# A change to a kernel

A Trainium2 kernel in raw Bass. Each change is traced through the code before it is run; then its result is given, and at the end why.

## The inputs

From the reference program:

~~~python
D_MODEL = 2048
BATCH = 1
SEQ = 256
DEPTH = 2
D_MIX = D_MODEL
D_POOL = D_MIX // 2
POOL_WINDOWS = (2, 4, 8, 16)
N_POOL_GROUPS = len(POOL_WINDOWS)
POOL_C = D_POOL // N_POOL_GROUPS
N_HEADS = 8
NOPE_DIM = 128
ROPE_DIM = 64
V_DIM = 128
D_ATT = N_HEADS * V_DIM
Q_LORA = D_MODEL // 4
KV_LORA = D_MODEL // 4
ROPE_THETA = 10000.0
Q_BLOCK = 128
D_IN = D_POOL + Q_LORA + KV_LORA + ROPE_DIM
D_FF = 5632
CONV_W = 3
PLE_DIM = 256
EPS = 1e-6
kernel_name = 'hybrid_pool_mla_convffn_ple'
_drawn_inputs = setup_inputs
def setup_inputs(seed: int = 0) -> dict:
    key = jax.random.key(seed)
    ks = jax.random.split(key, 24)
    f32 = jnp.float32
    def nrm(k, shape, fan_in):
        return jax.random.normal(k, shape, f32) * (fan_in ** -0.5)
    def gain(k, shape):
        return 1.0 + 0.02 * jax.random.normal(k, shape, f32)
    return {
        'x': jax.random.normal(ks[0], (BATCH, SEQ, D_MODEL), f32),
        'p': jax.random.normal(ks[1], (DEPTH, BATCH, SEQ, PLE_DIM), f32),
        'positions': jnp.broadcast_to(jnp.arange(SEQ, dtype=jnp.int32), (BATCH, SEQ)),
        'norm_mix_g': gain(ks[2], (DEPTH, D_MODEL)),
        'w_in': nrm(ks[3], (DEPTH, D_MODEL, D_IN), D_MODEL),
        'pool_w': nrm(ks[4], (DEPTH, N_POOL_GROUPS, POOL_C, POOL_C), POOL_C),
        'pool_scale': gain(ks[5], (DEPTH, D_POOL)),
        'q_norm_g': gain(ks[6], (DEPTH, Q_LORA)),
        'w_uq': nrm(ks[7], (DEPTH, Q_LORA, N_HEADS * (NOPE_DIM + ROPE_DIM)), Q_LORA),
        'kv_norm_g': gain(ks[8], (DEPTH, KV_LORA)),
        'w_ukv': nrm(ks[9], (DEPTH, KV_LORA, N_HEADS * (NOPE_DIM + V_DIM)), KV_LORA),
        'w_out': nrm(ks[10], (DEPTH, D_MIX, D_MODEL), D_MIX),
        'norm_ffn_g': gain(ks[11], (DEPTH, D_MODEL)),
        'w_up': nrm(ks[12], (DEPTH, D_MODEL, 2 * D_FF), D_MODEL),
        'conv_w': nrm(ks[13], (DEPTH, CONV_W, D_FF), CONV_W),
        'conv_b': 0.01 * jax.random.normal(ks[14], (DEPTH, D_FF), f32),
        'w_down': nrm(ks[15], (DEPTH, D_FF, D_MODEL), D_FF),
        'norm_ple_g': gain(ks[16], (DEPTH, D_MODEL)),
        'w_ple': nrm(ks[17], (DEPTH, PLE_DIM, D_MODEL), PLE_DIM),
        'w_ple_gate': nrm(ks[18], (DEPTH, D_MODEL, D_MODEL), D_MODEL),
        'final_norm_g': gain(ks[19], (D_MODEL,)),
    }
def setup_inputs(seed=0):
    import zlib
    import numpy as np
    out = dict(_drawn_inputs(seed))
    spreads = {}
    factors = {'norm_mix_g': 3.844,
     'pool_scale': 3.944,
     'q_norm_g': 8.0,
     'kv_norm_g': 8.0,
     'norm_ffn_g': 3.499,
     'conv_b': 8.0,
     'norm_ple_g': 8.0,
     'final_norm_g': 2.917}
    for name, (base, spread) in spreads.items():
        noise = np.random.default_rng([zlib.crc32(name.encode()), seed]).standard_normal(out[name].shape)
        drawn = base * np.exp(spread * noise) if base else spread * noise
        out[name] = __import__('jax').numpy.asarray(drawn.astype(out[name].dtype))
    for name, factor in factors.items():
        out[name] = (out[name] * factor).astype(out[name].dtype)
    return out
~~~

## The kernel

This version passes the check below. Parts that the changes do not touch are left out, as marked.

~~~python
from contextlib import ExitStack
import numpy as np
import concourse.bass as bass
from concourse import mybir
P = 128
F32 = mybir.dt.float32
F32R = mybir.dt.float32r
I32 = mybir.dt.int32
ACT = mybir.ActivationFunctionType
ALU = mybir.AluOpType
POOL_WINDOWS = (2, 4, 8, 16)
HEADS, NOPE, ROPE, VDIM = 8, 128, 64, 128
# ... lines 13 to 90 left out
def build(nc, x, p, positions, norm_mix_g, w_in, pool_w, pool_scale, q_norm_g, w_uq, kv_norm_g, w_ukv,
          w_out, norm_ffn_g, w_up, conv_w, conv_b, w_down, norm_ple_g, w_ple, w_ple_gate, final_norm_g, out):
    L, D, _ = w_in.shape
# ... lines 94 to 100 left out
    N_BLK, UNITS, KT = plan["n_blk"], plan["units"], plan["kt"]
    CH, BL, JB = plan["chunk"], plan["block"], plan["job"]
    CHUNKS, BLOCKS, JOBS = plan["chunks"], plan["blocks"], plan["jobs"]
    LKT = LORA // P
    PKT = D_POOL // P
# ... lines 106 to 112 left out
    SCALE = float(NOPE + ROPE) ** -0.5
# ... lines 114 to 132 left out
    POOL_S = 3 * KT
    FKT = D_FF // P
    TAP = [POOL_S + PKT + t * FKT for t in range(3)]
    BIAS = TAP[2] + FKT
    G_Q = BIAS + FKT
# ... lines 138 to 140 left out
    with ExitStack() as ctx:
        def sb(name, shape, dt=F32, scope=ctx):
            return scope.enter_context(nc.sbuf_tensor(name, shape, dt))
        def sem(name):
            return ctx.enter_context(nc.semaphore(name))
# ... lines 146 to 181 left out
        prm = prm_all[:, L, :]
# ... lines 183 to 217 left out
        with ExitStack() as scope:
            gate_f = sb("gate_f", [P, 4, S], scope=scope)
            up_f = sb("up_f", [P, 4, S], scope=scope)
            conv = sb("conv", [P, 4, S], scope=scope)
# ... lines 222 to 243 left out
        w_used = sem("w_used")
        pair_ready = sem("pair_ready")
        acc_free = [sem(f"acc_free{i}") for i in range(2)]
        t_ready = sem("t_ready")
        t_done = sem("t_done")
        x_landed = [sem(f"x_landed{i}") for i in range(N_BLK)]
        mix_landed = sem("mix_landed")
        rows_landed = sem("rows_landed")
        conv_landed = sem("conv_landed")
        lat_landed = sem("lat_landed")
        pos_landed = sem("pos_landed")
        p_landed = sem("p_landed")
        fin_landed = sem("fin_landed")
        stored = sem("stored")
        pool_setup = sem("pool_setup")
        dve_setup = sem("dve_setup")
        act_setup = sem("act_setup")
        prm_t = sem("prm_t")
        prm_ready = sem("prm_ready")
        h_ready = sem("h_ready")
        sq_done = sem("sq_done")
        sq_lat_done = sem("sq_lat_done")
        rstd_step = sem("rstd_step")
        rstd_done = sem("rstd_done")
        lat_norm = sem("lat_norm")
        hT_hi = sem("hT_hi")
        lat_hi = sem("lat_hi")
        kr_out = sem("kr_out")
        kr_step = sem("kr_step")
        kr_hi = sem("kr_hi")
        u_lo = sem("u_lo")
        win_step = sem("win_step")
        diff_done = sem("diff_done")
        diff_hi = sem("diff_hi")
        diff_lo = sem("diff_lo")
        qr_step = sem("qr_step")
        qr_hi = sem("qr_hi")
        qk_hi = sem("qk_hi")
        v_hi = sem("v_hi")
        ypool_hi = sem("ypool_hi")
        s_ready = sem("s_ready")
        e_done = sem("e_done")
        p_rec = sem("p_rec")
        p_norm = sem("p_norm")
        s_sum = sem("s_sum")
        pt_hi = sem("pt_hi")
        y_hi = sem("y_hi")
        rows_wide = sem("rows_wide")
        rows_done = sem("rows_done")
        gate_step = sem("gate_step")
        up_done = sem("up_done")
# ... lines 295 to 300 stand in the diff
        g_hi = sem("g_hi")
        g_lo = sem("g_lo")
        p_hi = sem("p_hi")
        ple_step = sem("ple_step")
        fin_done = sem("fin_done")
        fin_gained = sem("fin_gained")
        fin_wide = sem("fin_wide")
        fin_step = sem("fin_step")
        fin_last = sem("fin_last")
        first_rows = sem("first_rows")
        h_part = sem("h_part")
        corners_zero = sem("corners_zero")
        corner_folded = sem("corner_folded")
        h_kept = sem("h_kept")
        s_step = sem("s_step")
        s_split_hi = sem("s_split_hi")
        s_split_lo = sem("s_split_lo")
        t_made = sem("t_made")
        staged = sem("staged")
        added = sem("added")
        stage_free = sem("stage_free")
        stage_seen = sem("stage_seen")
        sums = ((corner_b[:, 0], corner_b[:, 1], corner_b[:, 2], corner_b[:, 3]),
                (corner_3[:, 0], corner_3[:, 1], corner_3[:, 2], corner_4[:, :]))
        LAT_Q, LAT_KV = 0, LKT
        DIFF = 2 * LKT
        Q_T, K_T = 0, HEADS
        HJ = KT // 2
        SQ = N_BLK - 1
        STEPS = 4 + 2 + 2 + 4 + 5
        WIN_STEPS = 1 + 2 * (2 + 1) + sum(w.bit_length() for w in POOL_WINDOWS)
        def half_of(m):
            return m % HALF_SLOTS
        def span(m):
            i = m // 2 - CH["ckr"]
            n = LATE[i % len(LATE)] // 2 * LW if 0 <= i < 2 * len(LATE) else HALF
            return (m % 2) * n, n
        def block_ready(eng, l, b):
            eng.wait_ge(w_used, l * HALVES + (HALF_SLOTS + LAST[b] + 1))
        def halves_used(eng, l, m, w=None):
            base = l * HALVES if w is None else l * HALVES + w * UNIT_HALVES
            eng.wait_ge(w_used, base + (HALF_SLOTS + m + 1))
        def chunk_of(m):
            return m // 2 if m < M_DOWN else (m - EXTRA) // 2
        B11, B21, B22, T1, T3, T2, T4 = range(CORNERS)
        X_AT = (0, 1, 2, 3, 5, 8, 11, 14)
        FORM_AT = (4, 6, 7, 9, 10, 12, 13)
        X_APART, FORM_APART = tuple(range(8)), tuple(range(8, PHASE))
        T_ORDER = (T1, T3, T2, T4)
        FORM_IN = {B11: (0, 0), B21: (0, 1), B22: (1, 1), T1: (0, 0), T3: (1, 0), T2: (1, 1), T4: (0, 1)}
        Q_MIXED, X_MIXED = (3, 4), (0, 1, 2, 5)
# ... lines 352 to 374 left out
        def scalar_of(col):
            return prm[:, col:col + 1]
# ... lines 377 to 382 left out
        def _(sp):
# ... lines 384 to 414 left out
            def rows(w, l, k0, nk, cols, n):
                view = w.rearrange("l (k p) n -> l p k n", p=P)
                return view[bass.ds(l, 1), :, bass.ds(k0, nk), bass.ds(cols, n)].rearrange("l p k n -> p (l k) n")
            def square(w, l, k4, col):
                return rows(w, l, 4 * k4, 4, col, BLK), CHUNK, BLK
            def heads_cols(w, l, width, k0, nk, c0, n):
                view = w.rearrange("l (p k) (h c) -> l p (k h) c", k=LKT, c=width)
                return view[bass.ds(l, 1), :, HEADS * k0:HEADS * (k0 + nk), c0:c0 + n].rearrange(
                    "l p k n -> p (l k) n")
            for l in range(L):
# ... lines 425 to 452 left out
                load(l, c, (pool_w[bass.ds(l, 1)].rearrange("l g (k p) n -> p (l g k) n", p=P), CHUNK, 2 * P))
# ... lines 454 to 515 left out
        def _(pool):
# ... lines 517 to 548 left out
            def factor(done, src, dst, n_terms, step0, halved=False):
                k = 0
                pool.wait_ge(rstd_done, done + 1)
                if src.shape[-1] == N_BLK and len(src.shape) == 3:
                    pool.tensor_tensor(part[:, :, :], src[:, :, 0:2], src[:, :, 2:4], ALU.add).then_inc(rstd_step, 1)
                    pool.wait_ge(rstd_step, step0 + 1)
                    pool.tensor_tensor(mean[:, :], part[:, :, 0], part[:, :, 1], ALU.add).then_inc(rstd_step, 1)
                    pool.wait_ge(rstd_step, step0 + 2)
                    k, src = 2, mean[:, :]
                pool.tensor_tensor(mean[:, :], src, consts[:, n_terms, :], ALU.mult).then_inc(rstd_step, 1)
                pool.wait_ge(rstd_step, step0 + k + 1)
                pool.tensor_tensor(mean[:, :], mean[:, :], consts[:, C_EPS, :], ALU.add).then_inc(rstd_step, 1)
                pool.wait_ge(rstd_step, step0 + k + 2)
                ins = pool.tensor_tensor(dst[:, :], mean[:, :], consts[:, C_POWER, :], ALU.pow)
                if halved:
                    ins.then_inc(rstd_step, 1)
                    pool.wait_ge(rstd_step, step0 + k + 3)
                    ins = pool.tensor_tensor(dst[:, :], dst[:, :], consts[:, C_HALF, :], ALU.mult)
# ... lines 567 to 570 left out
            for l in range(L):
# ... lines 572 to 580 left out
                pool.dma_start(p_tok[:, :, :], p_v[bass.ds(l, 1)].rearrange("l p t n -> p (l t) n")).then_inc(
# ... lines 582 to 586 left out
                def products_added(v, second):
                    p1, p7, p6, p5 = sums[second]
                    j = 2 * second
                    for k, dst in ((B11, p1), (B21, h[:, 0, j * BLK:(j + 1) * BLK]),
# ... lines 591 to 594 left out
                        pool.dma_start(dst, stage[:, k, :], accum_op=ALU.add).then_inc(added, 16)
# ... lines 596 to 608 left out
            for j in range(N_BLK - 1):
                pool.wait_ge(h_ready, 3 * N_BLK * L + 1 + j)
                cols = slice(j * BLK, (j + 1) * BLK)
                pool.tensor_tensor(h_g[:, :, cols], h[:, :, cols],
                                   fin_g[:, cols].unsqueeze(1).broadcast_to([P, TT, BLK]), ALU.mult).then_inc(
# ... lines 614 to 617 left out
            for dst, a, b, op in ((part[:, :, 0], sumsq[:, :, 0], sumsq[:, :, 1], ALU.add),
                                  (part[:, :, 1], part[:, :, 0], sumsq[:, :, 2], ALU.add),
                                  (part[:, :, 0], part[:, :, 1], consts[:, C_D, :], ALU.mult),
                                  (part[:, :, 1], part[:, :, 0], consts[:, C_EPS, :], ALU.add)):
# ... lines 622 to 629 left out
        def _(act):
# ... lines 631 to 646 left out
            def steps(l, a, b):
                for m in range(a, b):
                    if l * HALVES + m + AHEAD < L * HALVES:
                        split(l, m + AHEAD)
            act.sem_inc(sq_done, TT)
            def gained(l, job, dst, kt, gain, done):
                act.wait_ge(t_ready, turned(l, job))
                for i in range(2):
                    ins = copy(dst[0][:, kt + i, :], tps[:, job % T_BANKS, i * S:(i + 1) * S], ACT.Copy,
                               scale=scalar_of(gain + i))
# ... lines 657 to 687 left out
            def last_tanh(l, t):
# ... lines 689 to 694 left out
                copy(sg[:, 1, t, :], acc[b % 2][:, t, :], ACT.Tanh, scale=rstd["ple"][:, t:t + 1]).then_inc(
# ... lines 696 to 698 left out
            for l in range(L):
# ... lines 700 to 724 left out
                def latent(i):
                    b = BL["cq"] + 2 * i
                    block_ready(act, l, b)
                    if i == 0:
                        act.wait_ge(rstd_done, 5 * l + 2)
                        for t in range(TT):
                            copy(lat[:, i, t, :], acc[b % 2][:, t, :], ACT.Copy,
                                 scale=rstd["mix"][:, t:t + 1]).then_inc(acc_free[b % 2], 1)
                    else:
                        for t in range(TT):
                            copy(kr_in[:, t, :], acc[b % 2][:, t, KVR:LW], ACT.Copy,
                                 scale=rstd["mix"][:, t:t + 1]).then_inc(kr_out, 1)
                        for t in range(TT):
                            copy(lat[:, i, t, LW:LORA], acc[b % 2][:, t, 0:KVR], ACT.Copy,
                                 scale=rstd["mix"][:, t:t + 1]).then_inc(acc_free[b % 2], 1)
# ... lines 740 to 754 left out
                for t in range(TT):
                    copy(lat[:, 1, t, 0:LW], acc[b % 2][:, t, 0:LW], ACT.Copy,
                         scale=rstd["mix"][:, t:t + 1]).then_inc(acc_free[b % 2], 1)
# ... lines 758 to 826 left out
                def pool_rows(n):
                    b = BL["poolw"] + n
                    block_ready(act, l, b)
                    for k in range(4):
                        kt = 4 * n + k
                        copy(xb[0][:, kt, :], acc[b % 2][:, k // 2, (k % 2) * S:(k % 2 + 1) * S], ACT.Copy,
                             scale=scalar_of(POOL_S + kt)).then_inc(ypool_hi, 1)
                for i in range(HEADS + 2):
# ... lines 835 to 840 left out
                        copy(xb[0][:, PKT + i - 2, :], tps[:, JY[i - 2] % T_BANKS, 0:S], ACT.Copy).then_inc(y_hi, 1)
                    if 1 <= i <= HEADS:
                        act.wait_ge(t_ready, turned(l, JT[i - 1]))
                        copy(pt[0][:, :], tps[:, JT[i - 1] % T_BANKS, 0:3 * P], ACT.Copy).then_inc(pt_hi, 1)
                    if i < HEADS:
                        act.wait_ge(s_ready, HEADS * l + i + 1)
                        copy(prob[:, i % 2, 0:P], prob[:, i % 2, 0:P], ACT.Exp, bias=nmx[:, i % 2, 0:1],
                             scale=SCALE, accum_out=psums[:, i % 2, 0:1])
                        copy(prob[:, i % 2, P:3 * P], prob[:, i % 2, P:3 * P], ACT.Exp, bias=nmx[:, i % 2, 1:2],
                             scale=SCALE, accum_out=psums[:, i % 2, 1:2]).then_inc(e_done, 1)
                    if i == 1:
                        pool_rows(1)
                        steps(l, 50, 51)
                    elif 1 < i <= HEADS:
                        steps(l, 49 + i, 50 + i)
                def norm_job(job0, i, dst, gain):
                    gained(l, job0 + i, dst, 2 * i, gain + 2 * i, hT_hi)
                def out_job(j):
                    for i in (2 * j, 2 * j + 1):
                        norm_job(JB["ffn_norm"], i, xa, G_FFN)
                steps(l, 59, 66)
                squares(l, 0, 1)
                out_job(0)
                steps(l, 66, 70)
                squares(l, 1, 2)
                out_job(1)
                steps(l, 70, 78)
                squares(l, 2, 3)
                out_job(2)
                steps(l, 78, 86)
                squares(l, 3, 4)
                out_job(3)
                def split_u(v, n, apart):
                    at, half = raw_half(n, apart)
                    c = CH["ffn"] + 2 * (KT // 4) + at
                    m = M_UNIT + n
                    act.wait_ge(raw_landed[c % RAW_SLOTS], l * (CHUNKS // RAW_SLOTS * 16)
                                + v * (UNIT_CHUNKS // RAW_SLOTS * 16) + (c // RAW_SLOTS * 16 + 16))
                    if form_of(n, apart) in T_ORDER:
                        act.wait_ge(t_made, made(l, v, n // PHASE, T_ORDER.index(form_of(n, apart)) + 1))
                    act.wait_ge(w_used, l * HALVES + v * UNIT_HALVES + (m + 1))
                    copy(w_hi[:, half_of(m), :], raw[:, c % RAW_SLOTS, half * HALF:(half + 1) * HALF],
                         ACT.Copy).then_inc(hi_done, 1)
                def gate_low(used):
                    for k in range(2):
                        used()
                        copy(gate_f[:, 2 * k:2 * k + 2, :], acc[k][:, :, S:2 * S], ACT.Copy).then_inc(gate_lo, 1)
                def silu(u):
                    act.wait_ge(conv_done, UNITS * l + u + 1)
                    copy(gate_f[:, :, :], conv[:, :, :], ACT.Silu).then_inc(silu_done, 1)
                def up_low(u, used):
# ... lines 892 to 902 stand in the diff
                    def go(a, b):
                        for n in range(a, b):
                            split_u(v, n + AHEAD, apart)
                    def take(second, k, bank, scale=None):
                        n = PHASE * second + (FORM_APART if apart and second else FORM_AT)[k]
                        halves_used(act, l, M_UNIT + n, v)
                        if k == B11:
                            act.wait_ge(stage_free, phases(l, v, second))
                        if scale is not None:
                            copy(stage[:, k, :], bank, ACT.Copy, scale=rstd["ffn"][:, scale:scale + 1]).then_inc(staged, 1)
                            return
                        copy(stage[:, k, :], bank, ACT.Copy).then_inc(staged, 1)
                    go(0, 2)
                    up_low(u - 1, lambda: halves_used(act, l, M_UNIT - 1, v))
                    go(2, 3)
                    act.wait_ge(g_done, UNITS * l + u)
                    copy(gt[0][:, :, :], conv[:, :, :], ACT.Copy).then_inc(g_hi, 1)
                    go(3, 5)
                    act.wait_ge(s_step, 4 * (UNITS - 1) * l + 4 * v + 4)
                    copy(s_hi[:, :, :, :].rearrange("p c k s -> p (c k s)"), up_f[:, :, :].rearrange("p a s -> p (a s)"),
                         ACT.Copy).then_inc(s_split_hi, 1)
                    go(5, 7)
                    take(0, B11, tps[:, 0, :])
                    go(7, 9)
                    take(0, B21, tps[:, 1, :], 0)
                    go(9, 10)
                    take(0, B22, tps[:, 2, :], 0)
                    go(10, 12)
                    take(0, T1, tps[:, 3, :])
                    go(12, 13)
                    take(0, T3, tps[:, 0, :])
                    go(13, 15)
                    take(0, T2, tps[:, 1, :])
# ... lines 936 to 942 stand in the diff
                        take(1, B11, acc[0][:, 0, :])
                        go(22, 24)
                        take(1, B21, acc[0][:, 1, :], 0)
                        go(24, 25)
                        take(1, B22, acc[1][:, 0, :], 0)
                        go(25, 27)
                        take(1, T1, acc[1][:, 1, :])
                        go(27, 28)
                        take(1, T3, acc[0][:, 0, :])
                        go(28, 30)
                        take(1, T2, acc[0][:, 1, :])
                        take(1, T4, acc[1][:, 0, :], 1)
                        return
                    go(21, 25)
                    up_low(u, lambda: halves_used(act, l, M_UNIT + PHASE + 7, v))
                    go(25, 26)
                    take(1, B11, acc[0][:, 0, :])
                    go(26, 27)
                    take(1, B21, acc[0][:, 1, :], 0)
                    act.wait_ge(g_done, UNITS * l + UNITS)
                    copy(xa[0][:, 0:4, :], conv[:, :, :], ACT.Copy).then_inc(g_hi, 1)
                    go(27, 28)
                    take(1, B22, acc[1][:, 0, :], 0)
                    go(28, 29)
                    take(1, T1, acc[1][:, 1, :])
                    go(29, 30)
                    take(1, T3, tps[:, 0, :])
                    take(1, T2, tps[:, 1, :])
                    take(1, T4, tps[:, 2, :], 1)
                first_unit()
                with act.Fori(1, UNITS - 1) as u:
                    unit(u, u - 1, False)
                unit(UNITS - 1, UNITS - 2, True)
                d0 = M_DOWN
                def ple_job(j):
                    for i in (2 * j, 2 * j + 1):
                        norm_job(JB["ple_norm"], i, xb, G_PLE)
                steps(l, d0, d0 + 1)
                act.wait_ge(t_ready, turned(l, JB["p"]))
                copy(ppt[0][:, :, :].rearrange("p a b -> p (a b)"), tps[:, JB["p"] % T_BANKS, :], ACT.Copy).then_inc(
                    p_hi, 1)
                steps(l, d0 + 1, d0 + 3)
                e0 = d0 + 2 * N_BLK
                def pw_out(i):
                    for k in range(2):
                        b = BL["ple"] + 4 * i + k
                        if k == 0:
                            act.wait_ge(pair_ready, 5 * l + 4 + i)
                        else:
                            block_ready(act, l, b)
                        for t in range(TT):
                            copy(pw[:, i, t, k * BLK:(k + 1) * BLK], acc[b % 2][:, t, :], ACT.Copy).then_inc(
                                acc_free[b % 2], 1)
                def gate_tanh(j):
# ... lines 997 to 1003 left out
                    for t in range(TT):
                        if j == N_BLK - 1:
                            last_tanh(l, t)
                        else:
                            copy(sg[:, j % 2, t, :], acc[b % 2][:, t, :], ACT.Tanh,
                                 scale=rstd["ple"][:, t:t + 1]).then_inc(acc_free[b % 2], 1)
# ... lines 1010 to 1042 left out
            def scale_rows(t):
                act.wait_ge(rstd_done, 5 * L + 2 + t)
                act.wait_ge(fin_gained, 2)
                copy(h_g[:, t, 0:2 * BLK], h_g[:, t, 0:2 * BLK], ACT.Copy, scale=rstd["final"][:, t:t + 1]).then_inc(
# ... lines 1047 to 1059 left out
        def _(dve):
# ... lines 1061 to 1076 left out
            dve.tensor_copy(prm[:, 0:KT], acc[1][:, 0, 0:KT]).then_inc(prm_ready, 1)
# ... lines 1078 to 1086 left out
            def steps(l, a, b):
                for m in range(a, b):
                    if l * HALVES + m + AHEAD < L * HALVES:
                        split(l, m + AHEAD)
            def lo(dst, src, hi, gain=None):
                if gain is None:
                    return dve.tensor_tensor(dst, src, hi.bitcast(F32), ALU.subtract)
                return dve.scalar_tensor_tensor(dst, src, gain, hi.bitcast(F32), ALU.mult, ALU.subtract)
# ... lines 1095 to 1110 left out
            def angles():
# ... lines 1112 to 1115 left out
                for t in range(TT):
                    step(dve.tensor_scalar(ang[:, t, :], inv_freq[:, :], pos_f[:, t:t + 1], None, ALU.mult))
                after()
                for i in range(2):
                    step(dve.tensor_scalar(turns[:, i], ang[:, :, :], float(1.0 / (2.0 * np.pi)), 0.25 * i, ALU.mult,
                                           ALU.add))
                after()
                magic = 1.5 * 2.0 ** 23
                step(dve.tensor_scalar(turns[:, :], turns[:, :], magic, None, ALU.add))
# ... lines 1125 to 1130 left out
                for i in range(2):
                    step(dve.scalar_tensor_tensor(red[:, i], turns[:, i], -parts[0], ang[:, :, :], ALU.mult, ALU.add))
                after()
                for c in parts[1:]:
                    step(dve.scalar_tensor_tensor(red[:, :], turns[:, :], -c, red[:, :], ALU.mult, ALU.add))
                    after()
                step(dve.tensor_scalar(red[:, 1], red[:, 1], float(np.pi / 2), None, ALU.add))
# ... lines 1138 to 1140 left out
            def all_gains():
# ... lines 1142 to 1147 left out
                dve.tensor_copy(prm[:, KT:N_PRM], prm_all[:, 0, KT:N_PRM]).then_inc(prm_ready, 1)
            for l in range(L):
# ... lines 1150 to 1165 left out
                def latent(i):
                    dve.wait_ge(rstd_done, 5 * l + 3 + i)
                    for t in range(TT):
                        ins = dve.tensor_scalar(lat[:, i, t, :], lat[:, i, t, :],
                                                rstd[("q", "kv")[i]][:, t:t + 1], None, ALU.mult)
# ... lines 1171 to 1185 left out
                dve.tensor_tensor(o1, x1, cos[:, :, :], ALU.mult)
                dve.tensor_tensor(kr_tmp[:, 0], x2, sin[:, :, :], ALU.mult)
                dve.tensor_tensor(o2, x2, cos[:, :, :], ALU.mult)
                dve.tensor_tensor(kr_tmp[:, 1], x1, sin[:, :, :], ALU.mult).then_inc(kr_step, 1)
                dve.wait_ge(kr_step, 3 * l + 1)
                dve.tensor_tensor(o1, o1, kr_tmp[:, 0], ALU.subtract)
                dve.tensor_tensor(o2, o2, kr_tmp[:, 1], ALU.add).then_inc(kr_step, 1)
                dve.wait_ge(kr_step, 3 * l + 2)
                dve.wait_ge(rstd_done, 5 * l + 2)
                for t in range(TT):
                    dve.tensor_scalar(u_pool[1][:, t, PAD:PAD + P], ident[:, :], 0.0, rstd["mix"][:, t:t + 1], ALU.mult,
                                      ALU.add)
# ... lines 1198 to 1215 left out
                def pooled(i):
# ... lines 1217 to 1220 left out
                    for k in range(2):
# ... lines 1222 to 1228 left out
                        win_next(dve.tensor_tensor(u[:, tiles, :], bank, u[:, tiles, :], ALU.add))
# ... lines 1230 to 1234 left out
                def by_mix_row(i):
                    u = u_pool[i][:, :, PAD:PAD + S]
                    win_ready()
                    win_next(dve.tensor_tensor(u, u, mix_row[:, :].unsqueeze(1).broadcast_to([P, 4, S]), ALU.mult))
                def windows(i, k):
# ... lines 1240 to 1244 left out
                    while shift < w:
                        to = win[:, flip]
                        win_ready()
                        win_next(dve.tensor_tensor(to[:, :, PAD:PAD + S], src[:, :, PAD:PAD + S],
                                                   src[:, :, PAD - shift:PAD + S - shift], ALU.add))
# ... lines 1250 to 1252 left out
                    win_next(dve.scalar_tensor_tensor(first, first, float(w),
                                                      inv_cnt[:, 0:w].unsqueeze(1).broadcast_to([P, 2, w]), ALU.mult,
                                                      ALU.mult))
                    win_ready()
                    dve.scalar_tensor_tensor(u[:, :, PAD:PAD + S], src[:, :, PAD:PAD + S], 1.0 / w,
                                             u[:, :, PAD:PAD + S], ALU.mult, ALU.subtract).then_inc(diff_done, 1)
# ... lines 1259 to 1277 left out
                for t in range(TT):
# ... lines 1279 to 1284 left out
                    dve.tensor_tensor(o1, q1, ct, ALU.mult)
                    dve.tensor_tensor(tmp[0], q2, st, ALU.mult).then_inc(qr_step, 1)
                    dve.tensor_tensor(o2, q2, ct, ALU.mult)
                    dve.tensor_tensor(tmp[1], q1, st, ALU.mult).then_inc(acc_free[b % 2], 1)
# ... lines 1289 to 1291 left out
                    dve.tensor_tensor(o2, o2, tmp[1], ALU.add).then_inc(qr_step, 1)
# ... lines 1293 to 1342 left out
                for i in range(HEADS + 2):
                    k = i % 2
                    if i < HEADS:
# ... lines 1346 to 1348 left out
                        dve.tensor_tensor(prob[:, k, 0:P], bank[:, P:2 * P], mask[:, P:2 * P], ALU.add).then_inc(
                            s_sum, 1)
                        dve.tensor_tensor_reduce(prob[:, k, P:3 * P], bank[:, 2 * P:4 * P], mask[:, :], 1.0, MASKED,
                                                 ALU.add, ALU.max, mx[:, k, 1:2])
                        dve.wait_ge(s_sum, HEADS * l + i + 1)
                        dve.tensor_tensor_reduce(prob[:, k, 0:P], bank[:, 0:P], prob[:, k, 0:P], 1.0, MASKED,
                                                 ALU.add, ALU.max, mx[:, k, 0:1]).then_inc(t_done, 1)
                        dve.wait_ge(t_done, JOBS * l + JS[i] + 1 + T_BANKS)
                        dve.tensor_scalar(nmx[:, k, :], mx[:, k, :], -SCALE, None, ALU.mult).then_inc(s_ready, 1)
# ... lines 1358 to 1369 left out
                    if i < HEADS:
# ... lines 1371 to 1373 left out
                        dve.tensor_scalar(prob[:, k, 0:P], prob[:, k, 0:P], prec[:, k, 0:1], None, ALU.mult)
                        dve.tensor_scalar(prob[:, k, P:3 * P], prob[:, k, P:3 * P], prec[:, k, 1:2], None,
                                          ALU.mult).then_inc(p_norm, 1)
# ... lines 1377 to 1383 left out
                def add_block(l, b, j, kept=None):
                    block_ready(dve, l, b)
                    for t in range(TT):
                        hb = h[:, t, j * BLK:(j + 1) * BLK]
                        if b < BL["ffn"]:
                            ins = dve.tensor_tensor(hb, acc[b % 2][:, t, :], hb, ALU.add)
# ... lines 1390 to 1401 left out
                def by_token(dst, src, t):
                    return dve.scalar_tensor_tensor(dst, src, rstd["ffn"][:, t:t + 1], dst, ALU.mult, ALU.add)
# ... lines 1404 to 1410 left out
                steps(l, 66, 68)
                add_block(l, BL["out"] + 1, 1)
                steps(l, 68, 70)
                out_job(1)
                steps(l, 70, 76)
                add_block(l, BL["out"] + 2, 2)
                steps(l, 76, 78)
                out_job(2)
                steps(l, 78, 84)
                add_block(l, BL["out"] + 3, 3)
                steps(l, 84, 86)
                out_job(3)
                def split_u(v, n, apart):
                    at, half = raw_half(n, apart)
                    slot = (CH["ffn"] + 2 * (KT // 4) + at) % RAW_SLOTS
                    m = M_UNIT + n
                    dve.wait_ge(hi_done, l * HALVES + v * UNIT_HALVES + (m + 1))
                    dve.wait_ge(w_used, l * HALVES + v * UNIT_HALVES + (m + 1))
                    dve.tensor_tensor(w_lo[:, half_of(m), :], raw[:, slot, half * HALF:(half + 1) * HALF],
                                      w_hi[:, half_of(m), :].bitcast(F32), ALU.subtract).then_inc(lo_done, 1)
                def t_sum(v, second, apart, k):
                    c = CH["ffn"] + 2 * (KT // 4) + PHASE_CHUNKS * second + (Q_APART if apart and second else Q_MIXED)[0]
                    corner = [raw[:, (c + i) % RAW_SLOTS, a * HALF:(a + 1) * HALF] for i in range(2) for a in range(2)]
                    b11, b21, b12, b22 = corner
                    if k == 1:
                        dve.wait_ge(raw_landed[(c + 1) % RAW_SLOTS], l * (CHUNKS // RAW_SLOTS * 16)
                                    + v * (UNIT_CHUNKS // RAW_SLOTS * 16) + ((c + 1) // RAW_SLOTS * 16 + 16))
                    else:
                        dve.wait_ge(t_made, made(l, v, second, k - 1))
                    dst, a, b = ((b11, b12, b11), (b12, b22, b12), (b22, b22, b11), (b21, b21, b22))[k - 1]
                    dve.tensor_tensor(dst, a, b, ALU.subtract).then_inc(t_made, 1)
                def s_sums(v, k):
                    a11, a12 = conv[:, 0:2, 0:P], conv[:, 2:4, 0:P]
                    a21, a22 = conv[:, 0:2, P:S], conv[:, 2:4, P:S]
                    s_f = up_f[:, :, :].rearrange("p c (k s) -> p c k s", k=2)
                    dst, a, b, op = ((s_f[:, 1], a21, a22, ALU.add), (s_f[:, 2], a11, a21, ALU.subtract),
                                     (s_f[:, 3], s_f[:, 1], a11, ALU.subtract),
                                     (s_f[:, 0], a12, s_f[:, 3], ALU.subtract))[k]
                    if k == 0:
                        dve.wait_ge(g_done, UNITS * l + v + 1)
                    elif k >= 2:
                        dve.wait_ge(s_step, 4 * (UNITS - 1) * l + 4 * v + k)
                    dve.tensor_tensor(dst, a, b, op).then_inc(s_step, 1)
                def tap(u, t, ft):
                    return prm[:, bass.ds(4 * u + (TAP[t] + ft), 1)]
                def gate_sum(u, k):
                    dve.wait_ge(gate_lo, 2 * UNITS * l + 2 * u + (k + 1))
                    dve.tensor_tensor(gate_f[:, 2 * k:2 * k + 2, :], acc[k][:, :, 0:S], gate_f[:, 2 * k:2 * k + 2, :],
                                      ALU.add).then_inc(gate_step, 1)
                    dve.wait_ge(gate_step, 3 * UNITS * l + 3 * u + (k + 1))
                    dve.sem_inc(acc_free[k], 2)
# ... lines 1462 to 1481 stand in the diff
                def up_sum(u):
                    dve.wait_ge(up_lo, UNITS * l + u + 1)
                    dve.tensor_tensor(up_f[:, :, :], tps[:, :, 0:S], up_f[:, :, :], ALU.add).then_inc(up_done, 1)
                    dve.wait_ge(up_done, UNITS * l + u + 1)
                    dve.sem_inc(t_done, 4)
                def gated(u):
                    dve.wait_ge(silu_done, UNITS * l + u + 1)
                    dve.tensor_tensor(conv[:, :, :], up_f[:, :, :], gate_f[:, :, :], ALU.mult).then_inc(g_done, 1)
                def first_unit():
                    m0 = 2 * CH["ffn"]
                    def rows_spread():
                        dve.wait_ge(rstd_done, 5 * l + 5)
                        for t in range(TT):
                            ins = dve.tensor_scalar(up_f[:, t, 0:P], ident[:, :], 0.0, rstd["ffn"][:, t:t + 1],
                                                    ALU.mult, ALU.add)
                        ins.then_inc(rows_wide, 1)
                    def rows_kept():
                        dve.wait_ge(t_ready, turned(l, JB["rows"]))
                        dve.tensor_copy(rstd_row[:, :], tps[:, JB["rows"] % T_BANKS, 0:S]).then_inc(t_done, ROWS_JOBS)
                        dve.wait_ge(t_done, JOBS * l + (JB["ffn"] + T_BANKS))
                        dve.sem_inc(rows_done, 1)
                    steps(l, m0 + 2, m0 + 4)
                    rows_spread()
                    steps(l, m0 + 4, m0 + 8)
                    rows_kept()
                    steps(l, m0 + 8, m0 + 9)
                    dve.wait_ge(rows_done, l + 1)
                    gate_sum(0, 0)
# ... lines 1510 to 1518 stand in the diff
                    steps(l, m0 + 13, m0 + 15)
                    steps(l, m0 + 15, m0 + 16)
                def corners_summed(second, k):
                    p1, p7, p6, p5 = sums[second]
                    dst, src = ((p6, p1), (p7, p6), (p6, p5), (p5, p7))[k]
                    if k == 0:
                        dve.wait_ge(stage_free, phases(l, UNITS - 2, second) + 1)
                    else:
                        dve.wait_ge(corner_folded, 8 * l + 4 * second + k)
                    dve.tensor_tensor(dst, dst, src, ALU.add).then_inc(corner_folded, 1)
                def unit(u, v, apart):
                    def go(a, b):
                        for n in range(a, b):
                            split_u(v, n + AHEAD, apart)
                    go(0, 2)
                    up_sum(u - 1)
                    gated(u - 1)
                    go(2, 3)
                    s_sums(v, 0)
                    s_sums(v, 1)
                    dve.wait_ge(g_hi, UNITS * l + u)
                    lo(gt[1][:, :, :], conv[:, :, :], gt[0][:, :, :]).then_inc(g_lo, 1)
                    s_sums(v, 2)
                    s_sums(v, 3)
                    go(3, 4)
                    t_sum(v, 0, apart, 1)
                    go(4, 5)
                    t_sum(v, 0, apart, 2)
                    dve.wait_ge(s_split_hi, (UNITS - 1) * l + u)
                    dve.tensor_tensor(s_lo[:, :, :, :].rearrange("p c k s -> p (c k s)"),
                                      up_f[:, :, :].rearrange("p a s -> p (a s)"),
                                      s_hi[:, :, :, :].rearrange("p c k s -> p (c k s)").bitcast(F32),
                                      ALU.subtract).then_inc(s_split_lo, 1)
                    go(5, 6)
                    t_sum(v, 0, apart, 3)
                    go(6, 7)
                    t_sum(v, 0, apart, 4)
                    go(7, 10)
                    go(10, 12)
                    go(12, 17)
# ... lines 1559 to 1567 stand in the diff
                        go(19, 20)
                        t_sum(v, 1, apart, 2)
                        tap_0(u)
                        go(20, 21)
                        t_sum(v, 1, apart, 3)
                        go(21, 22)
                        t_sum(v, 1, apart, 4)
                        go(22, 25)
                        go(25, 27)
                        go(27, 30)
                        return
                    tap_1(u)
                    go(19, 20)
                    tap_0(u)
                    corners_summed(0, 0)
                    corners_summed(0, 1)
                    go(20, 21)
                    t_sum(v, 1, apart, 1)
                    corners_summed(0, 2)
                    corners_summed(0, 3)
                    go(21, 22)
                    t_sum(v, 1, apart, 2)
                    t_sum(v, 1, apart, 3)
                    go(22, 23)
                    t_sum(v, 1, apart, 4)
                    go(23, 25)
                    up_sum(u)
                    gated(u)
                    go(25, 27)
                    dve.wait_ge(g_hi, UNITS * l + UNITS)
                    lo(xa[1][:, 0:4, :], conv[:, :, :], xa[0][:, 0:4, :]).then_inc(g_lo, 1)
                    go(27, 28)
                    go(28, 29)
                    go(29, 30)
                first_unit()
                with dve.Fori(1, UNITS - 1) as u:
                    unit(u, u - 1, False)
                unit(UNITS - 1, UNITS - 2, True)
                d0 = M_DOWN
                e0 = d0 + 2 * N_BLK
                bd = BL["ple"] - N_BLK
                def ple_job(j):
                    for i in (2 * j, 2 * j + 1):
                        gained(l, JB["ple_norm"] + i, xb, 2 * i, G_PLE + 2 * i, hT_hi, 3 * HJ * l + 2 * HJ + i + 1)
                steps(l, d0, d0 + 1)
                dve.wait_ge(p_hi, l + 1)
                two = lambda x: x[:, :, :].rearrange("p a b -> p (a b)")
                lo(two(ppt[1]), tps[:, JB["p"] % T_BANKS, :], two(ppt[0])).then_inc(t_done, P_JOBS)
                steps(l, d0 + 1, d0 + 2)
                for j in range(N_BLK):
                    if j < 2:
# ... lines 1619 to 1631 left out
                def last_gain(t, cols):
                    dve.wait_ge(fin_landed, 16)
                    dve.tensor_tensor(h_g[:, t, cols], h[:, t, cols], fin_g[:, cols], ALU.mult).then_inc(fin_last, 1)
                def mean_of(t):
                    dve.wait_ge(sq_done, TT * (3 * N_BLK * L + SQ + 1) + t + 1)
                    dve.wait_ge(rstd_step, STEPS * L + 4)
                    dve.scalar_tensor_tensor(mean[:, t:t + 1], sumsq[:, t, SQ:SQ + 1], 1.0 / D, part[:, t:t + 1, 1],
                                             ALU.mult, ALU.add).then_inc(fin_step, 1)
                def scaled(t, cols):
# ... lines 1641 to 1643 left out
                    dve.tensor_scalar(h_g[:, t, cols], h_g[:, t, cols], rstd["final"][:, t:t + 1], None,
                                      ALU.mult).then_inc(fin_done, 1)
                def gate(j):
# ... lines 1647 to 1653 left out
                    def opened(t):
                        sgt = sg[:, j % 2, t, :]
                        dve.scalar_tensor_tensor(sgt, sgt, 1.0, pw[:, j // 2, t, pj], ALU.add,
                                                 ALU.mult).then_inc(ple_step, 1)
                    def added(t):
                        hb = h[:, t, j * BLK:(j + 1) * BLK]
                        dve.wait_ge(ple_step, TT * N_BLK * l + TT * j + t + 1)
                        return dve.scalar_tensor_tensor(hb, sg[:, j % 2, t, :], 0.5, hb, ALU.mult, ALU.add)
# ... lines 1662 to 1692 left out
                if l < L - 1:
                    dve.tensor_copy(prm, prm_all[:, l + 1, :]).then_inc(prm_ready, 1)
# ... lines 1695 to 1706 left out
        def _(pe):
# ... lines 1708 to 1764 left out
            def turn_gains():
# ... lines 1766 to 1768 left out
                for l in range(L):
                    pe.transpose(acc[1][:, l, 0:ROWS_G], rows_g[:, l, :], ident[0:ROWS_G, 0:ROWS_G])
                    pe.transpose(acc[1][:, l, TAP[0]:TAP[2]], rows_c[0][:, l, :], ident[0:2 * FKT, 0:2 * FKT])
                    ins = pe.transpose(acc[1][:, l, TAP[2]:G_Q], rows_c[1][:, l, :], ident[0:2 * FKT, 0:2 * FKT])
# ... lines 1773 to 1807 left out
            for l in range(L):
# ... lines 1809 to 2074 left out
                def down(m, b, g, v=None, job=None):
                    for i in range(2):
# ... lines 2077 to 2079 left out
                        for k in range(2):
                            cols = slice(k * BLK, (k + 1) * BLK)
                            for t in range(TT):
                                tok = slice(t * P, (t + 1) * P)
                                ft = 2 * i + k
                                if job is None:
                                    dst = acc[b % 2][:, t, :]
                                elif ft == 0:
# ... lines 2088 to 2090 left out
                                ins = three(dst, g[0][:, ft, tok], g[1][:, ft, tok], hi[:, cols],
                                            lo[:, cols], ft == 0, ft == 3)
# ... lines 2093 to 2110 left out
                def first_unit():
                    m0 = 2 * CH["ffn"]
                    bank_of = gate_bank(BL["ffn"], None)
                    by_rows(m0, bank_of, 0, 2, None, True)
# ... lines 2115 to 2117 left out
                    by_rows(m0, bank_of, 2, 6)
# ... lines 2119 to 2124 left out
                    by_rows(m0, bank_of, 6, 8)
                    by_rows(m0 + 8, up_bank(JB["ffn"], None), 0, 8)
# ... lines 2127 to 2312 left out
~~~

## The check

Each version is built for the chip and then run in the instruction-level simulator with its race detector on. The run must end, and the outputs must be finite and agree with the reference within bounds. A version can fail by a data race, a semaphore race, a deadlock, NaN or inf, wrong values, a read of memory that it has not written, or a refusal by the build. The simulator fills memory that was never written with NaN and refuses most reads of bytes that still belong to an earlier tile. The race detector takes semaphore waits and drains, with what follows from them, as order. Queue order serves between TensorE's matmuls and transposes, except in the row-tile case below; on another engine it does not order a compute instruction's write after an earlier compute instruction's read, whatever the distance. It also counts as data races, when nothing orders them, two engines on one PSUM bank and 32-partition quadrant, reads included; two matmuls from different row tiles of one tiling mode into one bank and quadrant; and two Pool instructions in which different Q7 cores both read or both write the same 16 partitions, the cores being counted from each operand's start partition. A wait on an engine's compute instruction covers its earlier compute instructions. Most reads of SBUF or PSUM bytes last written under another tensor's name are refused, padding included.

## Change 1, to the kernel above

~~~diff
--- before.py
+++ after.py
@@ -295,6 +295,7 @@
         gate_lo = sem("gate_lo")
         up_lo = sem("up_lo")
         conv_step = sem("conv_step")
+        tap_done = sem("tap_done")
         silu_done = sem("silu_done")
         conv_done = sem("conv_done")
         g_done = sem("g_done")
@@ -892,11 +893,19 @@
                     used()
                     act.wait_ge(conv_done, UNITS * l + u + 1)
                     copy(up_f[:, :, :], tps[:, :, S:2 * S], ACT.Copy).then_inc(up_lo, 1)
+                def tap_2(u):
+                    act.wait_ge(gate_step, 3 * UNITS * l + 3 * u + 3)
+                    for ft in range(4):
+                        copy(conv[:, ft, :], gate_f[:, ft, :], ACT.Identity,
+                             bias=prm[:, bass.ds(4 * u + (BIAS + ft), 1)],
+                             scale=prm[:, bass.ds(4 * u + (TAP[2] + ft), 1)]).then_inc(tap_done, 1)
                 def first_unit():
                     m0 = 2 * CH["ffn"]
                     steps(l, m0 + 2, m0 + 9)
                     gate_low(lambda: block_ready(act, l, BL["ffn"]))
-                    steps(l, m0 + 9, m0 + 13)
+                    steps(l, m0 + 9, m0 + 11)
+                    tap_2(0)
+                    steps(l, m0 + 11, m0 + 13)
                     silu(0)
                     steps(l, m0 + 13, m0 + 16)
                 def unit(u, v, apart):
@@ -936,7 +945,9 @@
                     take(0, T4, tps[:, 2, :], 1)
                     go(15, 17)
                     gate_low(lambda: halves_used(act, l, M_UNIT + PHASE - 1, v))
-                    go(17, 21)
+                    go(17, 19)
+                    tap_2(u)
+                    go(19, 21)
                     silu(u)
                     if not apart:
                         go(21, 22)
@@ -1462,20 +1473,14 @@
                 def gate_normed():
                     dve.tensor_tensor(gate_f[:, :, :], gate_f[:, :, :],
                                       rstd_row[:, :].unsqueeze(1).broadcast_to([P, 4, S]), ALU.mult).then_inc(gate_step, 1)
-                def tap_2(u):
-                    dve.wait_ge(gate_step, 3 * UNITS * l + 3 * u + 3)
-                    for ft in range(4):
-                        dve.tensor_scalar(conv[:, ft, :], gate_f[:, ft, :], tap(u, 2, ft),
-                                          prm[:, bass.ds(4 * u + (BIAS + ft), 1)], ALU.mult,
-                                          ALU.add).then_inc(conv_step, 1)
                 def tap_1(u):
                     for ft in range(4):
-                        dve.wait_ge(conv_step, 8 * UNITS * l + 8 * u + (ft + 1))
+                        dve.wait_ge(tap_done, 4 * UNITS * l + 4 * u + (ft + 1))
                         dve.scalar_tensor_tensor(conv[:, ft, 1:S], gate_f[:, ft, 0:S - 1], tap(u, 1, ft), conv[:, ft, 1:S],
                                                  ALU.mult, ALU.add).then_inc(conv_step, 1)
                 def tap_0(u):
                     for ft in range(4):
-                        dve.wait_ge(conv_step, 8 * UNITS * l + 8 * u + (4 + ft + 1))
+                        dve.wait_ge(conv_step, 4 * UNITS * l + 4 * u + (ft + 1))
                         ins = dve.scalar_tensor_tensor(conv[:, ft, 2:S], gate_f[:, ft, 0:S - 2], tap(u, 0, ft),
                                                        conv[:, ft, 2:S], ALU.mult, ALU.add)
                     ins.then_inc(conv_done, 1)
@@ -1510,9 +1515,7 @@
                     gate_sum(0, 1)
                     steps(l, m0 + 9, m0 + 10)
                     gate_normed()
-                    steps(l, m0 + 10, m0 + 11)
-                    tap_2(0)
-                    steps(l, m0 + 11, m0 + 12)
+                    steps(l, m0 + 10, m0 + 12)
                     tap_1(0)
                     steps(l, m0 + 12, m0 + 13)
                     tap_0(0)
@@ -1559,9 +1562,7 @@
                     gate_sum(u, 0)
                     gate_sum(u, 1)
                     gate_normed()
-                    go(17, 18)
-                    tap_2(u)
-                    go(18, 19)
+                    go(17, 19)
                     if not apart:
                         t_sum(v, 1, apart, 1)
                         tap_1(u)
~~~

### Trace

1. Hunks in order.
   - A semaphore `tap_done` is added.
   - ACT gains `tap_2(u)`. It waits on `gate_step`, then does four `ACT.Identity` passes gate_f -> conv with bias and scale from `prm`, each incrementing `tap_done`.
   - ACT `first_unit`: `steps(l, m0 + 9, m0 + 13)` is cut at m0+11, with `tap_2(0)` between.
   - ACT `unit`: `go(17, 21)` is cut at 19, with `tap_2(u)` between.
   - DVE `tap_2` is removed. `tap_1` waits on `tap_done` 4·UNITS·l + 4u + ft + 1, and `tap_0` on `conv_step` 4·UNITS·l + 4u + ft + 1.
   - DVE `first_unit` and `unit` lose the calls, and the splits around them are joined.

2. Counts. D_FF = 5632 gives FKT = 44. Four feature tiles per unit give UNITS = 11.
   - `tap_done` rises 4 per unit. Layer 0: unit 0 gives 1..4, unit 5 gives 21..24, unit 10 gives 41..44. Layer 1 unit 0 waits for 45..48.
   - Calls are one in `first_unit`, u = 1..9 in the Fori, and u = 10 with `apart`: 11 per layer, which agrees.
   - `conv_step` now rises only in `tap_1`, 4 per unit. `tap_0` at l=0, u=0 waits 1..4, at u=5 waits 21..24, at l=1, u=10 waits 44+40+1..4 = 85..88. The old values were 8 per unit, and both places that used them were rewritten.
   - `gate_step` rises 3 per unit: `gate_sum` twice and `gate_normed`. The ACT value 3·11·l + 3u + 3 is met only by `gate_normed(u)`. Each semaphore has a single incrementing engine in the printed lines.

3. The removed DVE block carried `dve.wait_ge(gate_step, 3 * UNITS * l + 3 * u + 3)`. Does `tap_1`, which reads `gate_f[:, ft, 0:S - 1]`, still see `gate_normed` complete? The Trainium skill's Vector engine page says that a same-engine read after write is not safe without a semaphore. `tap_1` waits for `tap_done`, whose ACT instruction follows ACT's wait on that same `gate_step` value. The chain gate_normed -> ACT tap_2 -> DVE tap_1 orders it. Between them DVE runs only `go(17, 19)` and, when not apart, `t_sum(..., 1)` in `unit`, and `steps(l, m0 + 10, m0 + 12)` in `first_unit`, none touching gate_f or conv.

4. Can ACT now overwrite conv while DVE still reads it? For unit u, `s_sums(v, 0..3)` reads conv and `lo(gt[1], conv, gt[0])` reads conv; both precede `gate_normed` on DVE. ACT's wait on `gate_step` covers earlier DVE instructions. In layer 1 unit 0, the last conv read on DVE is `lo(xa[1][:, 0:4, :], conv, ...)` of layer 0, also earlier on DVE. Closed by the same wait.

5. ACT against itself matters more, since queue order does not put a write after an earlier read there.
   - `silu(u-1)` reads conv. DVE `gated(u-1)` waits `silu_done`, precedes `gate_normed(u)`, and ACT waits for the latter.
   - The `g_hi` copy reads conv on ACT. DVE waits `g_hi >= UNITS*l + u` before its `lo`, again ahead of `gate_normed(u)`. For u = 5, l = 0 that is g_hi >= 5, then gate_step = 18.
   - The last `g_hi` copy into `xa[0]` is met by DVE's wait for UNITS*l + UNITS.
   - New ACT reads of gate_f precede ACT's Silu write of gate_f. `silu(u)` waits `conv_done`, incremented by `tap_0`, which follows `tap_1`'s waits on all four `tap_done` values.
   - The next `gate_low(u+1)` write comes after that same wait.

6. Conv lives in a scoped allocation, so other tensors may share its bytes; those lines are left out. Does the moved first write lose any order the DVE write had? DVE `gate_sum` waits for `gate_lo`, covering ACT's earlier work, and ACT's wait on `gate_normed` inherits all that DVE had met. The old DVE write stood one `steps` call later (m0+10). ACT itself has run `steps(l, m0 + 9, m0 + 11)` with its own `w_used` waits by then. Nothing printed shows lost order.

7. Reads after the writes. `tap_1` on tile ft waits for `tap_done` of that tile, then updates columns 1:S. `tap_0` waits on `conv_step` of the tile and updates 2:S. Column 0 keeps tap 2 plus bias, column 1 gets taps 2 and 1. `silu` waits `conv_done`, which implies all ACT tap_2 writes. All of conv is written under its own name.

8. `prm` on ACT. The columns come from DVE copies: `prm[:, KT:N_PRM]` in layer 0 and `prm_all[:, l + 1, :]` afterwards. Both precede `gate_normed` on DVE, so the `gate_step` wait covers them. Can DVE overwrite `prm` for layer 1 under ACT's tap_2 of unit 10? `tap_1(10)` waited for `tap_done` on DVE long before that copy. Closed.

9. Operands. The Trainium skill's ScalarE page gives `func(scale * in + bias)`, with both as `[128,1]` pointers, and names identity among the functions in every set. Scale is TAP[2] and bias is BIAS, matching the old mult then add; the single rounding is negligible. conv and gate_f are fp32 SBUF tensors of S columns. `copy` already takes `bias` and `scale` in the Exp calls, though its body is left out. Inside `act.Fori` the offset 4u + const is register-held; DVE did the same, and ACT already uses u in wait values. Its largest u is 9 in the loop, within each 44-column run. Whether the builder accepts it in ACT's bias and scale is not shown.

10. Deadlock, unit u. ACT has done splits n = 17, 18 before waiting. DVE reaches `gate_normed` needing hi_done only to n = 16 and both `gate_lo`, already given. DVE then needs n = 17, 18 (done) and `tap_done` (ACT needs nothing more). `go(19, 20)` on DVE needs ACT's n = 19, issued after tap_2. `silu(u)` waits for `tap_0`, before which DVE needs only n = 19. T-form splits wait on t_made as before. In `apart` no corner sum precedes `tap_0`.

11. Deadlock, first unit. ACT stops after m0+10; DVE reaches `gate_normed` after m0+9, then runs m0+10 (done) and m0+11 (ACT supplies after tap_2), then `tap_1(0)`. ACT reaches `silu(0)` after m0+12; DVE needs m0+12 before `tap_0(0)`. No cycle.

12. Weighing. The riskiest new access is ACT's write of conv over earlier ACT and DVE reads; `act.wait_ge(gate_step, 3 * UNITS * l + 3 * u + 3)` closes it. The remaining doubt is build acceptance of register-offset bias and scale, and aliased bytes in unprinted lines. The forecast is a pass.

Verdict before the run: it passes the check (chance of passing: 88 in 100).

### Result

The version passed the check. It also gave the right result on a Trainium2 chip.

## Why change 1 passed

A near version failed with a semaphore race:

~~~text
SemaphoreRace: DVE (I-13785) waits for semaphore $170 conv_step >= 10, which can be met by Activation (I-2059) (incremented it to 10) and also by DVE (I-4707) (incremented it to 13): on hardware the wait may pass after either.
~~~

From that version to this one:

~~~diff
--- before.py
+++ after.py
@@ -296,4 +296,5 @@
         up_lo = sem("up_lo")
         conv_step = sem("conv_step")
+        tap_done = sem("tap_done")
         silu_done = sem("silu_done")
         conv_done = sem("conv_done")
@@ -898,5 +899,5 @@
                         copy(conv[:, ft, :], gate_f[:, ft, :], ACT.Identity,
                              bias=prm[:, bass.ds(4 * u + (BIAS + ft), 1)],
-                             scale=prm[:, bass.ds(4 * u + (TAP[2] + ft), 1)]).then_inc(conv_step, 1)
+                             scale=prm[:, bass.ds(4 * u + (TAP[2] + ft), 1)]).then_inc(tap_done, 1)
                 def first_unit():
                     m0 = 2 * CH["ffn"]
@@ -1475,10 +1476,10 @@
                 def tap_1(u):
                     for ft in range(4):
-                        dve.wait_ge(conv_step, 8 * UNITS * l + 8 * u + (ft + 1))
+                        dve.wait_ge(tap_done, 4 * UNITS * l + 4 * u + (ft + 1))
                         dve.scalar_tensor_tensor(conv[:, ft, 1:S], gate_f[:, ft, 0:S - 1], tap(u, 1, ft), conv[:, ft, 1:S],
                                                  ALU.mult, ALU.add).then_inc(conv_step, 1)
                 def tap_0(u):
                     for ft in range(4):
-                        dve.wait_ge(conv_step, 8 * UNITS * l + 8 * u + (4 + ft + 1))
+                        dve.wait_ge(conv_step, 4 * UNITS * l + 4 * u + (ft + 1))
                         ins = dve.scalar_tensor_tensor(conv[:, ft, 2:S], gate_f[:, ft, 0:S - 2], tap(u, 0, ft),
                                                        conv[:, ft, 2:S], ALU.mult, ALU.add)
~~~

The easiest place to break was the count behind `tap_1`. Tap 2 now runs on ACT and tap 1 on DVE, and DVE must know that ACT has finished tile `ft` of `conv`. The line that keeps it right is `dve.wait_ge(tap_done, 4 * UNITS * l + 4 * u + (ft + 1))`: only ACT increments `tap_done`, so value k means k ACT tiles. `conv_step` is now incremented only by `tap_1` on DVE.

In the near version both engines incremented `conv_step`. The message's wait, `conv_step >= 10`, fits l = 0, u = 1, ft = 1 (8 + 2). ACT's second tile brings 10. DVE's `tap_1` on tile 0 waits only for 9, so on hardware its own increment could bring 10 before ACT's second tile landed. In the simulated run ACT had already reached 12, so DVE's increment showed as 13. `tap_1` could then update a tile that ACT had not finished. That the second instruction is `tap_1` on tile 0 is likely, since the message gives ids only.

The deciding rule, that an increment which a wait did not count and which could meet it in place of a counted one must be ordered after the wait or after the increments that it counted, is inferred from the message. Write-after-read on `conv` is held by ACT's `act.wait_ge(gate_step, 3 * UNITS * l + 3 * u + 3)`. `tap_2` only reads `gate_f`, and the later Silu write of it is held by `act.wait_ge(conv_done, UNITS * l + u + 1)`.

The trace in hindsight. The forecast was right. Step 2 decided it, with "Each semaphore has a single incrementing engine in the printed lines". Recounted: `tap_done` 1..4, 21..24, 41..44, then 45..48; `conv_step` 85..88 at l = 1, u = 10; FKT 44, UNITS 11. Step 12 ranked the `conv` overwrite as riskiest, while the near version broke on the shared count that step 2 had closed. Steps 6 and 9 rested partly on left-out lines: the bytes `conv` may share, the body of `copy`, and the acceptance of register-held offsets as bias and scale. The pass settles the last two for the build and the checker, and the correct chip result settles them for that run.

To carry over. When one stage of a chain moves to another engine, check whether the semaphore it increments is also incremented by the stage that waits on it. If it is, and those increments are ordered neither after the wait nor after the increments that it counts, a count can be met by the waiter's own increments; a semaphore for each engine, with both strides recounted, removes the race.
